# A change to a kernel

A Trainium2 kernel in raw Bass. Each change is traced through the code before it is run; then its result is given, and at the end why.

## The inputs

From the reference program:

~~~python
D_MODEL = 1024
BATCH = 1
SEQ = 1024
DEPTH = 1
CHUNK = 64
BLOCK = 128
N_META = 16
FRONT = BLOCK
META_START = FRONT - N_META
N_MIXERS = 3
SB_DIM = 128
SB_HEADS = D_MODEL // SB_DIM
DIFF_DIM = 128
DIFF_HEADS = D_MODEL // (2 * DIFF_DIM)
SWA_DIM = 64
SWA_Q_HEADS = D_MODEL // SWA_DIM
SWA_KV_HEADS = SWA_Q_HEADS // 8
SWA_GROUP = SWA_Q_HEADS // SWA_KV_HEADS
WINDOW = 128
WINDOW_CHUNKS = WINDOW // CHUNK
D_FF = 2816
ROPE_THETA = 10000.0
RMS_EPS = 1e-5
NEG = -1e30
HI = lax.Precision.HIGHEST
kernel_name = "hybrid_stickbreak_diff_swa_macaron"
_drawn_inputs = setup_inputs
def setup_inputs(seed: int = 0) -> dict:
    key = jax.random.key(seed)
    ks = jax.random.split(key, 19)
    n_sb = len(range(0, DEPTH, N_MIXERS))
    n_diff = len(range(1, DEPTH, N_MIXERS))
    n_swa = len(range(2, DEPTH, N_MIXERS))
    def normal(k, shape, scale):
        return scale * jax.random.normal(k, shape, jnp.float32)
    def gain(k, shape):
        return 1.0 + 0.02 * jax.random.normal(k, shape, jnp.float32)
    swa_cols = (SWA_Q_HEADS + 2 * SWA_KV_HEADS) * SWA_DIM
    return {
        "x": normal(ks[0], (BATCH, SEQ, D_MODEL), 1.0),
        "meta_tokens": normal(ks[1], (N_META, D_MODEL), 1.0),
        "ffn1_norm": gain(ks[2], (DEPTH, D_MODEL)),
        "ffn1_w_in": normal(ks[3], (DEPTH, D_MODEL, 2 * D_FF), D_MODEL ** -0.5),
        "ffn1_w_out": normal(ks[4], (DEPTH, D_FF, D_MODEL), D_FF ** -0.5),
        "mix_norm": gain(ks[5], (DEPTH, D_MODEL)),
        "ffn2_norm": gain(ks[6], (DEPTH, D_MODEL)),
        "ffn2_w_in": normal(ks[7], (DEPTH, D_MODEL, 2 * D_FF), D_MODEL ** -0.5),
        "ffn2_w_out": normal(ks[8], (DEPTH, D_FF, D_MODEL), D_FF ** -0.5),
        "sb_w_qkv": normal(ks[9], (n_sb, D_MODEL, 3 * SB_HEADS * SB_DIM), D_MODEL ** -0.5),
        "sb_w_o": normal(ks[10], (n_sb, SB_HEADS * SB_DIM, D_MODEL), D_MODEL ** -0.5),
        "diff_w_qkv": normal(ks[11], (n_diff, D_MODEL, 3 * DIFF_HEADS * 2 * DIFF_DIM), D_MODEL ** -0.5),
        "diff_lambda": normal(ks[12], (n_diff, 4, DIFF_DIM), 0.1),
        "diff_subln": gain(ks[13], (n_diff, 2 * DIFF_DIM)),
        "diff_w_o": normal(ks[14], (n_diff, DIFF_HEADS * 2 * DIFF_DIM, D_MODEL), D_MODEL ** -0.5),
        "swa_w_qkv": normal(ks[15], (n_swa, D_MODEL, swa_cols), D_MODEL ** -0.5),
        "swa_sinks": normal(ks[16], (n_swa, SWA_Q_HEADS), 0.5),
        "swa_w_o": normal(ks[17], (n_swa, SWA_Q_HEADS * SWA_DIM, D_MODEL), D_MODEL ** -0.5),
        "final_norm": gain(ks[18], (D_MODEL,)),
    }
def setup_inputs(seed=0):
    import zlib
    import numpy as np
    out = dict(_drawn_inputs(seed))
    spreads = {}
    factors = {'meta_tokens': 3.045,
     'ffn1_norm': 6.193,
     'mix_norm': 4.176,
     'ffn2_norm': 8.0,
     'final_norm': 2.901}
    for name, (base, spread) in spreads.items():
        noise = np.random.default_rng([zlib.crc32(name.encode()), seed]).standard_normal(out[name].shape)
        drawn = base * np.exp(spread * noise) if base else spread * noise
        out[name] = __import__('jax').numpy.asarray(drawn.astype(out[name].dtype))
    for name, factor in factors.items():
        out[name] = (out[name] * factor).astype(out[name].dtype)
    return out
~~~

## The kernel

This version passes the check below. Parts that the changes do not touch are left out, as marked.

~~~python
from contextlib import ExitStack
import concourse.bass as bass
from concourse import mybir
F32 = mybir.dt.float32
F32R = mybir.dt.float32r
ALU = mybir.AluOpType
ACT = mybir.ActivationFunctionType
P = 128
BANK = 512
FRAMES, META, D_MODEL = 1024, 16, 1024
TOKENS = FRAMES + META
KT = D_MODEL // P
# ... lines 13 to 15 left out
HK = KT // 2
HEADS = 8
EPS = 1e-5
Q_SCALE = float(P) ** -0.5
# ... lines 20 to 22 left out
FFN1, QKV, FFN2 = range(3)
HALF = (TOKENS // 2, TOKENS // 2, FRAMES // 2)
UNIT_CHUNKS = (2, 2, 1)
BLOCKS = (FF_TILES, 3 * HEADS // 2, FF_TILES)
UNITS = tuple(blocks - 1 for blocks in BLOCKS)
PRODUCTS = 7
TARGETS = "abcdadc"
SLOT_OF = (0, 1, 2, 3, 4, 5, 3)
UNIT_BANKS = ({"a": 0, "b": 6, "c": 2, "d": 4}, {"a": 4, "b": 0, "c": 6, "d": 2}, {"a": 1, "b": 2, "c": 3, "d": 5})
NORM_BANKS = ((6, 4), (0, 2), (2, 4))
# ... lines 33 to 43 stand in the diff
SLOT_FREE = {2: 5, 1: 6, 5: 7, 3: 8}
FIRST_WEIGHTS = (0, 4, 2, 1, 5, 3)
def hi_count(v, k):
    return SPLIT.index(v) * HK + k + 1
def over(u, v):
    return PRODUCTS * u + (MADE.index(v) if isinstance(u, int) and u == 0 else v) + 1
META_TILE = FRAMES // P
X_TILES = [range(0, 5), range(5, META_TILE + 1)]
TILES = META_TILE + 1
PAIR_ORDER = (3, 2, 1, 0)
BLOCK_STEPS = {6: [(6, 9)], 7: [(7, 9)], 4: [(4, 6), (6, 9)], 5: [(5, 9)],
               2: [(2, 5), (5, 9)], 3: [(3, 5), (5, 9)], 0: [(0, 3), (3, 6), (6, 9)], 1: [(1, 5), (5, 9)]}
STEPS = [(b, t0, t1) for pair in PAIR_ORDER for b in (2 * pair, 2 * pair + 1) for t0, t1 in BLOCK_STEPS[b]]
S = len(STEPS)
# ... lines 58 to 64 stand in the diff
VT_SLOTS = (5, 8, 11)
SPLIT_SLOTS = {3: ("k", 0), 5: ("k", 1), 7: ("q", 0), 9: ("q", 1)}
WO_SLOTS = {4: 0, 8: 1}
def step_cols(s):
    _, t0, t1 = STEPS[s]
    at, end = t0 * P, min(t1 * P, TOKENS)
    return at, end - at
def first_step(s):
    return s == 0 or STEPS[s - 1][0] != STEPS[s][0]
def last_step(s):
    return STEPS[s][2] == TILES
# ... lines 76 to 79 left out
def before(s):
    return s - 3 if s >= 3 else (-2, -1, -3)[s]
def row_before(s):
    row = ROW_OF[STEPS[s][0]]
    same = [t for t in range(S) if ROW_OF[STEPS[t][0]] == row and STEPS[t][0] != STEPS[s][0]]
    earlier = [t for t in same if t < s]
    return earlier[-1] if earlier else max(same) - S
MIX_SLOTS = [max(s for s in range(S) if pair_of(s) == place) + W_LAG for place in range(PAIRS)]
VT_HI_SLOTS = [s + 1 for s in VT_SLOTS]
V_PARTS = len(VT_ROUNDS) + 1
VT_NEEDED = (2, 3, 3, 4)
def score_at(s):
    return P if step_cols(s)[1] < 2 * P else 0
O_ORDER = [(1, dt) for dt in range(KT)] + [(0, dt) for dt in (4, 5, 0, 1, 2, 3, 6, 7)]
O_BANKS = (6, 7, 0, 1)
RING_FREE, INPUT_FREE, LATE_INPUT_FREE = 10, 12, 14
OUT_TILES = FRAMES // P
OUT_ORDER = [(t, half) for t in range(4) for half in range(2)] + [(t, half) for half in range(2) for t in range(4, 8)]
OUT_AT = {17: ((0, 0), (0, 1)), 20: ((1, 0), (1, 1)), 23: ((2, 0), (2, 1)), 25: ((3, 0), (3, 1)),
          29: ((4, 0), (5, 0)), 30: ((6, 0),), 31: ((7, 0), (4, 1), (5, 1), (6, 1), (7, 1))}
TOTAL_AT = {19: 0, 22: 1, 25: 2, 27: 3}
SCALE_AT = {20: 0, 23: 1, 26: 2, 28: 3}
def out_bank(t, half):
    return 2 * (t % 2) + half if t < 4 else 4 * half + t - 4
def wait(engine, semaphore, value):
    if isinstance(value, int) and value <= 0:
        return
    engine.wait_ge(semaphore, value)
def build(nc, x, meta, gains_in, w1_in, w1_out, w2_in, w2_out, w_qkv, w_o, g_final, out):
    ctx = ExitStack()
    with ctx:
        def sbuf(name, shape, dtype):
            return ctx.enter_context(nc.sbuf_tensor(name, shape, dtype))
        def sem(name):
            return ctx.enter_context(nc.semaphore(name))
        h = sbuf("h", [P, KT, TOKENS], F32)
        def plain(name, at, cols):
# ... lines 117 to 123 stand in the diff
        mask = sbuf("mask", [P, 3 * P], F32R)
        ident = sbuf("ident", [P, P], F32)
        ones = sbuf("ones", [P, P], F32)
# ... lines 127 to 129 left out
        zero = sbuf("zero", [P, 1], F32)
        psum = ctx.enter_context(nc.psum_tensor("psum", [P, 8, BANK], F32))
        hidden_dram = nc.dram_tensor("hidden", (FF_TILES * P, TOKENS), F32).ap()
        qkv_dram = nc.dram_tensor("qkv", (3 * HEADS * P, META + TOKENS), F32).ap()[:, META:]
        def piece(arena, at, *dims):
# ... lines 135 to 137 left out
            flat = arena[:, at:at + size]
# ... lines 139 to 142 left out
            if len(dims) == 4:
                return flat.rearrange("p (a b c d) -> p a b c d", a=dims[0], b=dims[1], c=dims[2])
            return flat
        def banks(n, at):
            if UNIT_CHUNKS[n] == 1:
                return psum[:, at, 0:HALF[n]]
            return psum[:, at:at + 2, 0:HALF[n] // 2]
        def flat(n, ap):
            return ap if UNIT_CHUNKS[n] == 1 else ap.rearrange("p (c w) -> p c w", c=UNIT_CHUNKS[n])
# ... lines 152 to 160 stand in the diff
            return banks(n, UNIT_BANKS[n][name])
        sq_half = [piece(scratch, 4112, 2, HALF[n]) for n in range(3)]
        raw_gu = piece(scratch, 0, 2, KT, P)
        a11, a12 = raw_gu[:, 0, 0:HK], raw_gu[:, 0, HK:KT]
        a21, a22 = raw_gu[:, 1, 0:HK], raw_gu[:, 1, HK:KT]
        s3 = piece(scratch, 2048, HK, P)
        s2 = piece(scratch, 2560, HK, P)
        xy, c22, g0, g1, u0 = (scratch[:, 3072 + 520 * j:3072 + 520 * (j + 1)] for j in range(5))
# ... lines 169 to 175 stand in the diff
        raw_wo = [piece(scratch, at, HEADS, P) for at in (5672, 6712)]
        out_tiles = piece(scratch, 0, 4, D_MODEL)
        gain_row = piece(scratch, 4096, D_MODEL)
        square_out = piece(scratch, 6144, 2, BANK)
        ring = piece(arena, 0, 6, 2, HK, P)
        def region(j):
            at = 6 * 1024 + (PRODUCTS - 1 - j) * 4160
# ... lines 183 to 197 left out
        def row_part(s, at, n):
            row = ROW_OF[STEPS[s][0]]
            at -= (TILES - ROW_TILES[row]) * P
            return rows[row][:, at:at + n]
        const_set = sem("const_set")
        gains_loaded = sem("gains_loaded")
        x_loaded = [sem(f"x_loaded{i}") for i in range(META_TILE + 1)]
        x_transposed = sem("x_transposed")
        h_low = sem("h_low")
        h_high = sem("h_high")
        norms = [{name: sem(f"norm{n}_{name}") for name in
                  ("squared", "summed", "root", "rstd", "un", "hi", "lo", "lo_pool")} for n in range(3)]
        ffns = [{name: sem(f"ffn{n}_{name}") for name in
                 ("p_loaded", "p_hi", "p_lo", "p_used", "p_gate", "p_up", "w_loaded", "mixed", "w_hi", "w_lo", "used", "x_copied", "y", "w", "c22", "c21", "c12",
                  "silu0", "stored") + (("silu1", "hid0", "hid1", "d_loaded", "h_loaded", "d_hi", "h_hi",
                                         "d_lo", "h_lo", "down", "added") if n != QKV else ())}
                for n in range(3)]
        zero_set = sem("zero_set")
        k_loaded, q_loaded, v_loaded = sem("k_loaded"), sem("q_loaded"), sem("v_loaded")
# ... lines 217 to 223 stand in the diff
        w_transposed, w_t_hi, w_t_lo = sem("w_transposed"), sem("w_t_hi"), sem("w_t_lo")
        mixed = sem("mixed")
        o_hi, o_lo = sem("o_hi"), sem("o_lo")
        wo_loaded = [sem(f"wo_loaded{i}") for i in range(2)]
        wo_hi, wo_lo = sem("wo_hi"), sem("wo_lo")
        o_grouped, o_added = sem("o_grouped"), sem("o_added")
        out_transposed = sem("out_transposed")
        out_squared = sem("out_squared")
        out_total = sem("out_total")
        out_root = sem("out_root")
        out_rstd = sem("out_rstd")
        out_scaled = sem("out_scaled")
        out_stored = [sem(f"out_stored{i}") for i in range(4)]
# ... lines 237 to 240 left out
        def lo_made(engine, n, v, k):
            if v in LO_BY_DVE[n]:
                engine.wait_ge(norms[n]["lo"], HK * LO_BY_DVE[n].index(v) + k + 1)
            else:
                engine.wait_ge(norms[n]["lo_pool"], HK * LO_BY_POOL[n].index(v) + k + 1)
        block = ctx.enter_context(nc.Block())
        @block.sync
        def _(sp_eng):
            def load_x(t):
                rows = META if t == META_TILE else P
                src = meta[:, :] if t == META_TILE else x[t * P:(t + 1) * P, :]
                sp_eng.dma_start(x_tiles[0:rows, t, :], src).then_inc(x_loaded[t], 16)
# ... lines 253 to 263 left out
            def load_weights(n, u):
# ... lines 265 to 268 left out
                sp_eng.wait_ge(s["w_lo"], PRODUCTS * u - 2)
                sp_eng.dma_start(raw_gu[:, 1], up).then_inc(s["w_loaded"], 16)
            def store_plain(n):
# ... lines 272 to 277 left out
                for done, count, tile, begin, src in parts_of:
                    rows = (qkv_dram if n == QKV else hidden_dram)[tile * P:(tile + 1) * P, begin:begin + half]
                    sp_eng.wait_ge(s[done], count)
                    sp_eng.dma_start(rows, src[:, 0:half]).then_inc(s["stored"], 16)
            def store_hidden(n, u):
                s, half = ffns[n], HALF[n]
                rows = hidden_dram[bass.ds((u + 1) * P, P), :]
                sp_eng.wait_ge(s["hid0"], u + 1)
                sp_eng.dma_start(rows[:, 0:half], u0[:, 0:half]).then_inc(s["stored"], 16)
                sp_eng.wait_ge(s["hid1"], u + 1)
                sp_eng.dma_start(rows[:, half:2 * half], c22[:, 0:half]).then_inc(s["stored"], 16)
            def store_qkv(u):
                s, half = ffns[QKV], HALF[QKV]
                for done, tile, begin, src in (("silu0", 0, half, g0), ("c22", BLOCKS[QKV], 0, g1),
                                               ("c21", BLOCKS[QKV], half, u0), ("c12", 0, 0, c22)):
                    rows = qkv_dram[bass.ds((u + 1 + tile) * P, P), begin:begin + half]
                    sp_eng.wait_ge(s[done], u + 1)
                    sp_eng.dma_start(rows, src[:, 0:half]).then_inc(s["stored"], 16)
# ... lines 296 to 299 left out
            def load_hidden(n, i):
                s = ffns[n]
                rows = hidden_dram[bass.ds(i * (2 * P), 2 * P), 0:2 * HALF[n]].rearrange("(t p) d -> p t d", p=P)
                sp_eng.dma_start(raw_h[:, :, 0:2 * HALF[n]], rows).then_inc(s["h_loaded"], 16)
            def ffn(n):
# ... lines 305 to 310 left out
                sp_eng.wait_ge(s["w_lo"], PRODUCTS * (UNITS[n] - 1) + 5)
                sp_eng.wait_ge(s["mixed"], 4 * UNITS[n])
# ... lines 313 to 329 left out
            def load_k(hd):
                rows_of = qkv_dram[bass.ds((hd + HEADS) * P, P), :]
                frames, metas = rows_of[:, META:], rows_of[:, 0:META]
                wait(sp_eng, k_lo, 2 * hd)
                sp_eng.dma_start(raw_k[:, 0:FRAMES], frames).then_inc(k_loaded, 16)
                sp_eng.dma_start(raw_k[:, FRAMES:], metas).then_inc(k_loaded, 16)
            def load_q(hd):
                frames = qkv_dram[bass.ds(hd * P, P), META:]
                wait(sp_eng, q_lo, 2 * hd)
                sp_eng.dma_start(raw_q, frames).then_inc(q_loaded, 16)
            def load_v(hd):
                rows_of = qkv_dram[bass.ds((hd + 2 * HEADS) * P, P), :]
                frames, metas = rows_of[:, META:], rows_of[:, 0:META]
                wait(sp_eng, v_transposed, len(VT_ROUNDS) * hd)
# ... lines 344 to 358 left out
            sp_eng.wait_ge(ffns[QKV]["stored"], 64 * UNITS[QKV])
# ... lines 360 to 370 left out
            sp_eng.wait_ge(w_transposed, S * HEADS)
# ... lines 372 to 378 left out
            for t in range(4, OUT_TILES):
                for half in range(2):
                    cols = slice(half * BANK, (half + 1) * BANK)
# ... lines 382 to 387 left out
        def _(pool):
# ... lines 389 to 398 left out
            def weight_lo(n, v, count):
                slot, source = ring[:, SLOT_OF[v]], (a11, s2, a21, s3, a12, a22, s2)[v]
                pool.wait_ge(ffns[n]["w_hi"], count)
                nc.gpsimd.tensor_tensor(slot[:, 1], source, slot[:, 0].bitcast(F32), ALU.subtract)\
                    .then_inc(ffns[n]["w_lo"], 1)
            def plain_weights(n):
                for i, (half, up) in enumerate(PLAIN_SLOT):
                    slot = ring[:, PLAIN_SLOT[half, up]]
                    pool.wait_ge(ffns[n]["p_hi"], i + 1)
                    nc.gpsimd.tensor_tensor(slot[:, 1], (a11, a12, a21, a22)[2 * half + up],
                                            slot[:, 0].bitcast(F32), ALU.subtract).then_inc(ffns[n]["p_lo"], 1)
            def rows_lo(n, v):
                for k in range(HK):
                    ins = inputs(n, v)
                    pool.wait_ge(norms[n]["hi"], hi_count(v, k))
                    if (n, v, k) == (FFN2, 4, HK - 1):
                        pool.wait_ge(o_grouped, LATE_INPUT_FREE + 1)
                    nc.gpsimd.tensor_tensor(flat(n, ins[:, 1, k]), part(n, PART_OF[v], k),
                                            flat(n, ins[:, 0, k].bitcast(F32)), ALU.subtract)\
                        .then_inc(norms[n]["lo_pool"], 1)
            def units(n):
                s = ffns[n]
                def mix(out, in0, in1, op):
                    nc.gpsimd.tensor_tensor(out, in0, in1, op).then_inc(s["mixed"], 1)
                plain_weights(n)
                if n == FFN1:
                    rows_lo(n, 0)
                pool.wait_ge(s["w_loaded"], 32)
                mix(s3, a11, a21, ALU.subtract)
# ... lines 428 to 430 left out
                mix(s2, a21, a11, ALU.subtract)
                weight_lo(n, 0, 1)
                weight_lo(n, 4, 2)
                if n != FFN1:
# ... lines 435 to 441 stand in the diff
                mix(s2, a12, s2, ALU.subtract)
                weight_lo(n, 5, 5)
                weight_lo(n, 3, 6)
                for at, v in enumerate((0, 6, 1, 2, 4, 5)):
                    weight_lo(n, v, 7 + at)
                with pool.Fori(1, UNITS[n] - 1) as u:
                    for at, v in enumerate((3, 0, 6, 1, 2, 4, 5)):
                        weight_lo(n, v, PRODUCTS * u + 6 + at)
            def last_weight_lo(n, v, count):
                slot = ring[:, SLOT_OF[v]]
                pool.wait_ge(ffns[n]["w_hi"], PRODUCTS * (UNITS[n] - 1) + count)
                nc.gpsimd.tensor_tensor(slot[:, 1], {3: s3, 6: s2}[v], slot[:, 0].bitcast(F32), ALU.subtract)\
                    .then_inc(ffns[n]["w_lo"], 1)
# ... lines 455 to 473 left out
            def split(name, part, hd, j):
                dst, src, half, done, lo = ((k[j], raw_k, TOKENS // 2, k_hi, k_lo) if name == "k" else
                                            (q[j], raw_q, FRAMES // 2, q_hi, q_lo))
                cols = slice(part * half, (part + 1) * half)
                pool.wait_ge(done, 2 * hd + part + 1)
                nc.gpsimd.tensor_tensor(dst[:, 1, cols], src[:, cols], dst[:, 0, cols].bitcast(F32), ALU.subtract)\
                    .then_inc(lo, 1)
            def split_wo(dt):
                pool.wait_ge(wo_hi, dt + 1)
                nc.gpsimd.tensor_tensor(wo[dt][:, 1], raw_wo[dt % 2], wo[dt][:, 0].bitcast(F32), ALU.subtract)\
                    .then_inc(wo_lo, 1)
            def head(hd, j, last=False):
# ... lines 486 to 493 stand in the diff
                        split_wo(WO_SLOTS[s])
            units(FFN1)
            down(FFN1)
# ... lines 497 to 506 stand in the diff
                    head(2 * i + 2 - j, j)
            head(HEADS - 1, 1, last=True)
            for dt in range(2, KT):
                split_wo(dt)
            units(FFN2)
            down(FFN2)
        @block.scalar
        def _(act):
            def take_high(c):
                for t in X_TILES[c]:
                    cols = META if t == META_TILE else P
                    act.wait_ge(x_transposed, t + 1)
                    src = psum[:, 2 * (t % 2) + 1, :].rearrange("p (k c) -> p k c", k=4)[:, :, 0:cols]
                    nc.scalar.activation(h[:, 4:8, t * P:t * P + cols], src, ACT.Copy).then_inc(h_high, 1)
                act.wait_ge(h_high, X_TILES[c][-1] + 1)
                act.wait_ge(h_low, X_TILES[c][-1] + 1)
            def split_rows(n, v):
                for k in range(HK):
# ... lines 525 to 532 stand in the diff
                        .then_inc(norms[n]["hi"], 1)
            def norm_halves(n, tile_ready, orders=(range(KT), range(KT))):
                s, half = norms[n], HALF[n]
                def square(c, kt, m):
                    wait(act, s["summed"], m - 1)
# ... lines 538 to 548 left out
                for c in range(2):
                    for at, kt in enumerate(orders[c]):
                        if n == FFN2 and KT * c + at == RING_FREE + 1:
                            plain_weights(n)
                        if (n, c, at) in ((QKV, 1, KT - 2), (FFN2, 1, HK)):
                            split_rows(n, 0)
                        if (n, c, at) == (FFN2, 1, KT - 2):
                            early_weights(n)
                            split_rows(n, 4)
                        tile_ready(c, kt)
                        square(c, kt, KT * c + at)
                    if n == FFN1 and c == 0:
                        plain_weights(n)
                    if n == FFN1 and c == 1:
                        split_rows(n, 0)
                    root(c)
                if n != FFN2:
                    split_rows(n, 4)
                if n == FFN1:
                    early_weights(n)
            def weight_hi(n, v):
                source = (a11, s2, a21, s3, a12, a22, s2)[v]
                nc.scalar.activation(ring[:, SLOT_OF[v], 0], source, ACT.Copy).then_inc(ffns[n]["w_hi"], 1)
            def early_weights(n):
# ... lines 573 to 575 left out
            def plain_weights(n):
                s = ffns[n]
                if n == FFN2:
                    act.wait_ge(o_grouped, RING_FREE)
                act.wait_ge(s["p_loaded"], 32)
                for half, up in PLAIN_SLOT:
                    nc.scalar.activation(ring[:, PLAIN_SLOT[half, up], 0], (a11, a12, a21, a22)[2 * half + up], ACT.Copy)\
                        .then_inc(s["p_hi"], 1)
            def units(n):
                s, half = ffns[n], HALF[n]
                ffn, last_unit = n != QKV, UNITS[n] - 1
                def product_over(u, v):
# ... lines 588 to 597 stand in the diff
                    if ffn:
                        nc.scalar.activation(flat(n, g0[:, 0:half]), target(n, "a"), ACT.Silu).then_inc(s["silu0"], 1)
                    else:
                        act.wait_ge(s["stored"], 64 * u + 64)
                        nc.scalar.activation(flat(n, g0[:, 0:half])[:, ::-1, ::-1], target(n, "a"), ACT.Copy)\
                            .then_inc(s["silu0"], 1)
                def silu_second(u):
                    act.wait_ge(s["c12"], u + 1)
# ... lines 606 to 613 stand in the diff
                    else:
                        nc.scalar.activation(out[:, ::-1, ::-1], bank, ACT.Copy).then_inc(s["p_gate"], 1)
                def first_weight(v):
                    if SLOT_OF[v] in SLOT_FREE:
                        act.wait_ge(s["p_used"], SLOT_FREE[SLOT_OF[v]])
                    weight_hi(n, v)
                def first_unit():
                    split_rows(n, 7)
                    plain_gate(0)
                    split_rows(n, 6)
                    split_rows(n, 2)
# ... lines 625 to 636 stand in the diff
                    weight_hi(n, 0)
                    act.wait_ge(s["mixed"], 4)
                    product_over(0, 3)
# ... lines 640 to 646 left out
                def unit(u, last):
                    act.wait_ge(s["used"], PRODUCTS * u)
# ... lines 649 to 672 left out
            def down_hi(n, i, j):
                s = ffns[n]
                act.wait_ge(s["d_loaded"], 16 * i + 16)
                nc.scalar.activation(wd[j][:, 0], raw_d, ACT.Copy).then_inc(s["d_hi"], 1)
# ... lines 677 to 681 left out
            def down(n):
                s = ffns[n]
                downs = KT * (len(ALL_CHUNKS) if n == FFN1 else len(FRAME_CHUNKS))
                act.wait_ge(s["used"], PRODUCTS * (UNITS[n] - 1) + 4)
# ... lines 686 to 704 left out
            def split(name, part, hd, j):
                dst, src, half, loaded, count, hi = ((k[j], raw_k, TOKENS // 2, k_loaded, 32, k_hi) if name == "k" else
                                                     (q[j], raw_q, FRAMES // 2, q_loaded, 16, q_hi))
                cols = slice(part * half, (part + 1) * half)
                act.wait_ge(loaded, count * (hd + 1))
                nc.scalar.activation(dst[:, 0, cols], src[:, cols], ACT.Copy).then_inc(hi, 1)
            def split_wo(dt):
                if dt < 4:
                    act.wait_ge(scored, S * (HEADS - 1 if dt < 2 else HEADS))
# ... lines 714 to 718 left out
                nc.scalar.activation(wo[dt][:, 0], raw_wo[dt % 2], ACT.Copy).then_inc(wo_hi, 1)
            def transposed_hi(t, hd):
                block, t0, t1 = STEPS[t]
                place = pair_of(t)
                act.wait_ge(w_transposed, S * hd + t + 1)
                wait(act, mixed, PAIRS * hd + place - 1)
                dst = w_t[place % 2][:, 0, t0 - block // 2 * 2:t1 - block // 2 * 2, odd(t) * P:(odd(t) + 1) * P]
                src = psum[:, WT_BANKS[t % 2], 0:(t1 - t0) * P].rearrange("p (t c) -> p t c", c=P)
                nc.scalar.activation(dst, src, ACT.Copy).then_inc(w_t_hi, 1)
# ... lines 728 to 741 left out
            def head(hd, j, first=False, last=False):
                for s in range(S):
# ... lines 744 to 749 left out
                            mix_hi(place, hd)
                    if s in VT_HI_SLOTS:
                        take_v(VT_HI_SLOTS.index(s), hd)
# ... lines 753 to 763 stand in the diff
                        split_wo(WO_SLOTS[s])
            def take_v(r, hd):
                t0, t1 = VT_ROUNDS[r]
                whole = min(t1, META_TILE)
                act.wait_ge(v_transposed, len(VT_ROUNDS) * hd + r + 1)
                wait(act, mixed, PAIRS * hd)
                src = psum[:, VT_BANK, 0:(whole - t0) * P].rearrange("p (t d) -> p t d", d=P)
                nc.scalar.activation(v[:, 0, t0:whole, :], src, ACT.Copy).then_inc(v_hi, 1)
                if t1 > META_TILE:
# ... lines 773 to 779 stand in the diff
            head(0, 0, first=True)
            with act.Fori(0, HEADS // 2 - 1) as i:
                for j in (1, 0):
# ... lines 783 to 793 left out
            def square_out_of(t, half):
                m = OUT_ORDER.index((t, half))
                act.wait_ge(out_transposed, m + 1)
                wait(act, out_squared, m - 1)
                nc.scalar.activation(square_out[:, m % 2, :], psum[:, out_bank(t, half), :], ACT.Square,
                                     accum_out=stats[:, t, half:half + 1]).then_inc(out_squared, 1)
            def root_out_of(t):
                act.wait_ge(out_total, t + 1)
                nc.scalar.activation(stats[:, t, 3:4], stats[:, t, 2:3], ACT.Sqrt, scale=1.0 / D_MODEL,
                                     bias=eps[:, 0:1]).then_inc(out_root, 1)
            act.wait_ge(ffns[FFN2]["h_lo"], FF_PAIRS)
# ... lines 805 to 817 left out
        def _(dve):
            nc.vector.memset(eps[:], EPS).then_inc(zero_set, 1)
            nc.vector.memset(zero[:], 0.0).then_inc(zero_set, 1)
            for t in range(META_TILE + 1):
                cols = META if t == META_TILE else P
                dve.wait_ge(x_transposed, t + 1)
                src = psum[:, 2 * (t % 2), :].rearrange("p (k c) -> p k c", k=4)[:, :, 0:cols]
                nc.vector.tensor_copy(h[:, 0:4, t * P:t * P + cols], src).then_inc(h_low, 1)
# ... lines 826 to 829 left out
            def rows(n, name):
                (kt, c), half = ROWS[name], HALF[n]
                dve.wait_ge(norms[n]["rstd"], c + 1)
                for k in range(HK):
                    nc.vector.scalar_tensor_tensor(out=part(n, name, k),
                                                   in0=flat(n, h[:, kt + k, c * half:(c + 1) * half]),
                                                   scalar=gains[:, n, kt + k:kt + k + 1],
                                                   in1=banks(n, NORM_BANKS[n][c]),
                                                   op0=ALU.mult, op1=ALU.mult).then_inc(norms[n]["un"], 1)
            def combine(n, name, in0, in1, over_split=None):
                for k in range(HK):
                    dve.wait_ge(norms[n]["un"], STEPS_TO[name] - HK + k + 1)
                    if over_split is not None:
                        lo_made(dve, n, over_split, k)
                    nc.vector.tensor_tensor(part(n, name, k), part(n, in0, k), part(n, in1, k), ALU.subtract)\
# ... lines 845 to 850 stand in the diff
                                            flat(n, ins[:, 0, k].bitcast(F32)), ALU.subtract)\
                        .then_inc(norms[n]["lo"], 1)
            def combinations(n):
                def plain_up(c):
                    f, half = ffns[n], HALF[n]
                    dve.wait_ge(f["p_used"], 4 + 4 * c)
                    if n == QKV:
                        out, bank = flat(n, (u0, g1)[c][:, 0:half]), target(n, "cd"[c])
                        nc.vector.tensor_copy(out[:, ::-1, ::-1], bank).then_inc(f["p_up"], 1)
                    else:
                        dve.wait_ge(f["p_gate"], c + 1)
                        nc.vector.tensor_tensor(flat(n, (u0, c22)[c][:, 0:half]), flat(n, (g0, g1)[c][:, 0:half]),
                                                target(n, "cd"[c]), ALU.mult).then_inc(f["p_up"], 1)
                rows(n, "B12")
                rows(n, "B22")
# ... lines 866 to 876 stand in the diff
            def add_share(n, chunks, i, c, dt):
                (at, cols), m = chunks[c], c * KT + dt
                dve.wait_ge(ffns[n]["down"], KT * len(chunks) * i + m + 1)
                nc.vector.scalar_tensor_tensor(out=h[:, dt, at:at + cols], in0=psum[:, 4 + m % 4, 0:cols],
                                               scalar=0.5, in1=h[:, dt, at:at + cols],
                                               op0=ALU.mult, op1=ALU.add).then_inc(ffns[n]["added"], 1)
            def units(n):
                s, half = ffns[n], HALF[n]
                ffn, last_unit = n != QKV, UNITS[n] - 1
                def add(out, in0, bank, done, reverse=False):
# ... lines 887 to 889 left out
                    nc.vector.tensor_tensor(dst, flat(n, in0[:, 0:half]), target(n, bank), ALU.add).then_inc(s[done], 1)
                def mix(out, in0, in1, op):
                    nc.vector.tensor_tensor(out, in0, in1, op).then_inc(s["mixed"], 1)
                def product_over(u, v):
                    dve.wait_ge(s["used"], over(u, v))
                def unit(u, last):
# ... lines 896 to 907 left out
                    if not last:
                        dve.wait_ge(s["w_loaded"], 32 * u + 64)
                        dve.wait_ge(s["w_lo"], PRODUCTS * u + 6)
# ... lines 911 to 914 left out
                        dve.wait_ge(s["w_lo"], PRODUCTS * u + 8)
                        mix(s2, a21, a11, ALU.subtract)
                    product_over(u, 5)
                    if ffn:
# ... lines 919 to 921 left out
                        nc.vector.tensor_tensor(u0[:, 0:half], g0[:, 0:half], u0[:, 0:half], ALU.mult).then_inc(s["hid0"], 1)
                    else:
                        add(u0, xy, "d", "c21", reverse=True)
                    if not last:
                        dve.wait_ge(s["w_lo"], PRODUCTS * u + 11)
# ... lines 927 to 933 left out
                    else:
                        dve.wait_ge(s["c22"], u + 1)
# ... lines 936 to 953 left out
            def take_v(r, hd):
# ... lines 955 to 960 left out
                if t1 > META_TILE:
                    at = (META_TILE - t0) * P
                    nc.vector.tensor_tensor(v[0:META, 1, META_TILE, :], psum[0:META, VT_BANK, at:at + P],
                                            v[0:META, 0, META_TILE, :].bitcast(F32), ALU.subtract).then_inc(v_lo, 1)
            def transposed_lo(t, hd):
# ... lines 966 to 968 left out
                dve.wait_ge(w_t_hi, S * hd + t + 1)
# ... lines 970 to 972 left out
            def mix_lo(place, hd):
                cols = slice(PAIR_ORDER[place] * 2 * P, (PAIR_ORDER[place] + 1) * 2 * P)
                bank = MIX_BANKS[place % 2]
# ... lines 976 to 981 left out
                nc.vector.tensor_tensor(dst, src, hi.bitcast(F32), ALU.subtract).then_inc(o_lo, 1)
# ... lines 983 to 988 left out
            def head(hd, first=False):
                for s in range(S):
                    if not first:
# ... lines 992 to 994 left out
                    for place in range(PAIRS):
                        if MIX_SLOTS[place] + 1 == s:
                            mix_lo(place, hd)
# ... lines 998 to 1005 stand in the diff
                            dve.wait_ge(w_transposed, S * hd + row_before(s) + 1)
                        begin = 1.0
# ... lines 1008 to 1014 stand in the diff
                cols = slice((1 - chunk) * BANK, (2 - chunk) * BANK)
                dve.wait_ge(o_grouped, n + 1)
                nc.vector.tensor_tensor(h[:, dt, cols], psum[:, O_BANKS[n % 4], :][:, ::-1], h[:, dt, cols], ALU.add)\
# ... lines 1018 to 1032 left out
            dve.wait_ge(ffns[QKV]["used"], PRODUCTS * UNITS[QKV])
# ... lines 1034 to 1044 left out
                add_output(n)
            for n in range(KT, 2 * KT):
                if n == KT + 3:
                    reciprocal(FFN2, 0)
                if n == KT + 4:
                    rows(FFN2, "B11")
                if n == KT + 5:
                    rows(FFN2, "B21")
                add_output(n)
            reciprocal(FFN2, 1)
            combinations(FFN2)
            units(FFN2)
            down(FFN2, FRAME_CHUNKS)
            def total(t):
                dve.wait_ge(out_squared, OUT_ORDER.index((t, 1)) + 1)
                nc.vector.tensor_tensor(stats[:, t, 2:3], stats[:, t, 0:1], stats[:, t, 1:2], ALU.add)\
                    .then_inc(out_total, 1)
            def scale_rows(t):
# ... lines 1063 to 1069 left out
                for half in range(2):
                    cols = slice(half * BANK, (half + 1) * BANK)
                    nc.vector.scalar_tensor_tensor(out=out_tiles[:, t % 4, cols], in0=psum[:, out_bank(t, half), :],
                                                   scalar=stats[:, t, 3:4], in1=gain_row[:, cols],
                                                   op0=ALU.mult, op1=ALU.mult).then_inc(out_scaled, 1)
            def last_turns():
                s, groups = ffns[FFN2], 2 * KT * (FF_PAIRS - 2)
                for q in range(4 * KT):
                    at, dt = q // (2 * KT) * BANK, q % KT
                    dve.wait_ge(s["down"], groups + q + 1)
                    nc.vector.scalar_tensor_tensor(out=h[:, dt, at:at + BANK], in0=psum[:, 4 + dt % 4, :],
                                                   scalar=0.5, in1=h[:, dt, at:at + BANK],
                                                   op0=ALU.mult, op1=ALU.add).then_inc(s["added"], 1)
# ... lines 1083 to 1093 left out
        def _(pe):
# ... lines 1095 to 1099 left out
            def transpose_x(c):
                for t in X_TILES[c]:
                    rows = META if t == META_TILE else P
# ... lines 1103 to 1111 left out
            def sums(n, c, ats=range(KT)):
                s, bank = norms[n], NORM_BANKS[n][c]
                for at in ats:
# ... lines 1115 to 1117 left out
                    cols = half // parts_of
# ... lines 1119 to 1123 left out
            def units(n):
                s = ffns[n]
                cols = HALF[n] // UNIT_CHUNKS[n]
                def multiply(v, kts):
# ... lines 1128 to 1134 left out
                    if kts[-1] == HK - 1:
                        last.then_inc(s["used"], 1)
                def plain_unit():
# ... lines 1138 to 1141 left out
                    for i, ((half, up), v, name) in enumerate(PLAIN):
# ... lines 1143 to 1145 left out
                        elif i == 4:
                            pe.wait_ge(norms[n]["un"], STEPS_TO["B22"] + HK)
# ... lines 1148 to 1155 left out
                        last.then_inc(s["p_used"], 1)
                def first_unit():
                    for v in MADE:
                        pe.wait_ge(s["w_lo"], {0: 1, 4: 2, 2: 3, 1: 4, 5: 5, 3: 6, 6: 8}[v])
                        if v in (0, 1):
                            pe.wait_ge(s["p_gate"], v + 1)
                        elif v in (2, 3):
                            pe.wait_ge(s["p_up"], v - 1)
# ... lines 1164 to 1167 left out
                        else:
                            pe.wait_ge(s["c22"], 1)
# ... lines 1170 to 1172 left out
                def unit(u):
                    pe.wait_ge(s["w_lo"], PRODUCTS * u)
                    pe.wait_ge(s["silu0"], u)
                    multiply(0, range(HK))
                    pe.wait_ge(s["w_lo"], PRODUCTS * u + 2)
                    pe.wait_ge(s["y"], u)
                    multiply(1, range(HK))
                    pe.wait_ge(s["w_lo"], PRODUCTS * u + 3)
                    wait(pe, s["c12"], u)
                    multiply(2, range(HK))
                    pe.wait_ge(s["w_lo"], PRODUCTS * u + 6)
                    wait(pe, s["c21"], u)
# ... lines 1185 to 1189 left out
                    if isinstance(u, int) and u == UNITS[n] - 1:
                        pe.wait_ge(s["w_lo"], PRODUCTS * UNITS[n])
                    else:
                        pe.wait_ge(s["w_lo"], PRODUCTS * u + 8)
                    pe.wait_ge(s["c22"], u + 1)
# ... lines 1195 to 1200 left out
            def down_phase(n, chunks):
                s, adds = ffns[n], KT * len(chunks)
                def down(i, j, c, norm=None):
                    at, cols = chunks[c]
# ... lines 1205 to 1221 left out
                pe.wait_ge(s["c21"], UNITS[n])
# ... lines 1223 to 1236 left out
            def transpose_out(t, half):
# ... lines 1238 to 1242 left out
                elif t >= 4 and half == 0:
                    pe.wait_ge(s["added"], 2 * KT * FF_PAIRS - HK)
# ... lines 1245 to 1339 left out
            def output_group(n):
                chunk, dt = O_ORDER[n]
                cols = slice(chunk * BANK, (chunk + 1) * BANK)
# ... lines 1343 to 1393 left out
~~~

## The check

Each version is built for the chip and then run in the instruction-level simulator with its race detector on. The run must end, and the outputs must be finite and agree with the reference within bounds. A version can fail by a data race, a semaphore race, a deadlock, NaN or inf, wrong values, a read of memory that it has not written, or a refusal by the build. The simulator fills memory that was never written with NaN and refuses most reads of bytes that still belong to an earlier tile.

## Change 1, to the kernel above

~~~diff
--- before.py
+++ after.py
@@ -33,11 +33,11 @@
 PART_OF = ("B11", "T2", "T1", "T3", "B21", "T4", "B22", "B12")
 MADE = (0, 4, 2, 3, 1, 5, 6)
 SPLIT = (0, 4, 7, 6, 2, 3, 1, 5)
-REGION_OF = ((0, 1, 2, 3, 4, 5, 6, 1), (4, 6, 0, 2, 5, 1, 3, 6), (0, 1, 3, 4, 2, 5, 6, 1))
+REGION_OF = ((0, 1, 2, 3, 4, 5, 6, 3), (4, 6, 0, 2, 5, 1, 3, 2), (0, 1, 3, 4, 2, 5, 6, 4))
 STEPS_TO = {"B11": 0, "B21": 4, "B12": 8, "B22": 12, "T1": 16, "T3": 20, "T2": 24, "T4": 28}
 ROWS = {"B11": (0, 0), "B21": (HK, 0), "B12": (0, 1), "B22": (HK, 1)}
-LO_BY_DVE = ((4, 6, 3, 1, 5), (6, 3, 1, 5), (6, 3, 1, 5))
-LO_BY_POOL = ((0, 7, 2), (0, 4, 7, 2), (0, 4, 7, 2))
+LO_BY_DVE = ((4, 6, 2, 3, 1, 5), (6, 2, 3, 1, 5), (6, 2, 3, 1, 5))
+LO_BY_POOL = ((0, 7), (0, 4, 7), (0, 4, 7))
 PLAIN = (((0, 0), 0, "a"), ((1, 0), 0, "c"), ((0, 1), 4, "a"), ((1, 1), 4, "c"),
          ((0, 0), 7, "b"), ((1, 0), 7, "d"), ((0, 1), 6, "b"), ((1, 1), 6, "d"))
 PLAIN_SLOT = {(0, 0): 2, (0, 1): 5, (1, 0): 1, (1, 1): 3}
@@ -58,7 +58,6 @@
 PAIRS = len(PAIR_ORDER)
 ROW_AT, ROW_TILES = (0, 9 * P, 17 * P), (9, 8, 4)
 ROW_OF = {6: 2, 7: 0, 4: 1, 5: 2, 2: 0, 3: 1, 0: 0, 1: 1}
-BETA_AT = (7736, 2688, 3088)
 SCORE_BANKS, WT_BANKS, MIX_BANKS, VT_BANK = (0, 1, 2), (3, 4), (5, 6), 7
 T_LAG, SPLIT_LAG, W_LAG = 3, 4, 6
 VT_ROUNDS = ((6, 9), (2, 6), (0, 2))
@@ -117,7 +116,7 @@
             with nc.sbuf_tensor(name + "_at", [P, at], F32), nc.sbuf_tensor(name, [P, cols], F32) as there:
                 return there
         plain_x = plain("plain_x", 6 * 1024, (META_TILE + 1) * D_MODEL)
-        plain_regions = {j: plain(f"plain{j}", 6 * 1024 + (PRODUCTS - 1 - j) * 4160, 4160) for j in range(1, 6)}
+        plain_regions = {j: plain(f"plain{j}", 6 * 1024 + (PRODUCTS - 1 - j) * 4160, 4160) for j in (1, 5, 6)}
         arena = sbuf("arena", [P, 35392], F32R)
         scratch = sbuf("scratch", [P, 8320], F32)
         ident_r = sbuf("ident_r", [P, P], F32R)
@@ -152,9 +151,7 @@
         def part(n, name, k):
             if name in ("B11", "T1"):
                 return flat(n, scratch[:, 5672 + k * HALF[n]:5672 + (k + 1) * HALF[n]])
-            if name == "B21":
-                return flat(n, (xy, c22, u0, scratch[:, 7752:])[k][:, 0:HALF[n]])
-            v, low = {"B12": (3, 1), "T3": (3, 1), "B22": (5, 0), "T2": (5, 0), "T4": (5, 1)}[name]
+            v, low = {"B21": (1, 0), "B12": (1, 1), "T3": (1, 1), "B22": (5, 0), "T2": (5, 0), "T4": (5, 1)}[name]
             at = (low * HK + k) * HALF[n]
             return flat(n, plain_regions[REGION_OF[n][v]][:, at:at + HALF[n]])
         def target(n, name):
@@ -169,7 +166,6 @@
         raw_d = piece(scratch, 0, 2, D_MODEL)
         raw_h = piece(scratch, 5672, 2, TOKENS)
         rows = [scratch[:, at:at + tiles * P] for at, tiles in zip(ROW_AT, ROW_TILES)]
-        beta = [scratch[:, at:at + cols] for at, cols in zip(BETA_AT, (BANK, 400, 400))]
         raw_v = piece(scratch, 3592, TOKENS)
         raw_k = piece(scratch, 5672, TOKENS)
         raw_q = piece(scratch, 6712, FRAMES)
@@ -217,7 +213,6 @@
         k_hi, k_lo, q_hi, q_lo = sem("k_hi"), sem("k_lo"), sem("q_hi"), sem("q_lo")
         v_transposed, v_hi, v_lo = sem("v_transposed"), sem("v_hi"), sem("v_lo")
         scored = sem("scored")
-        broken = sem("broken")
         kept = sem("kept")
         left = sem("left")
         weights = sem("weights")
@@ -435,7 +430,6 @@
                     rows_lo(n, 0)
                     rows_lo(n, 4)
                 rows_lo(n, 7)
-                rows_lo(n, 2)
                 weight_lo(n, 2, 3)
                 weight_lo(n, 1, 4)
                 pool.wait_ge(s["w_lo"], 4)
@@ -486,8 +480,15 @@
                 for s in range(S):
                     at, n = step_cols(s)
                     row = row_part(s, at, n)
+                    behind = row_part(s, at + 1, n)
                     pool.wait_ge(left, S * hd + s + 1)
-                    nc.gpsimd.tensor_tensor(row, beta[s % 3][:, 0:n], row, ALU.mult).then_inc(weights, 1)
+                    if first_step(s):
+                        key = row[:, 0:1]
+                        nc.gpsimd.tensor_tensor(key, key, key, ALU.subtract)
+                        row, behind = row[:, 1:], behind[:, 1:]
+                    else:
+                        pool.wait_ge(weights, S * hd + s)
+                    nc.gpsimd.tensor_tensor(row, row, behind, ALU.subtract).then_inc(weights, 1)
                     if s in SPLIT_SLOTS and not last:
                         split(*SPLIT_SLOTS[s], hd + 1, 1 - j)
                     if s in WO_SLOTS and last:
@@ -497,10 +498,10 @@
             units(QKV)
             last_weight_lo(QKV, 3, 6)
             last_weight_lo(QKV, 6, 7)
+            for part_of in (("k", 0), ("k", 1), ("q", 0), ("q", 1)):
+                split(*part_of, 0, 0)
             pool.wait_ge(ffns[QKV]["w_lo"], PRODUCTS * UNITS[QKV])
             nc.gpsimd.memset(scratch[:, 0:21 * P], 0.0).then_inc(const_set, 1)
-            for part_of in (("k", 0), ("k", 1), ("q", 0), ("q", 1)):
-                split(*part_of, 0, 0)
             head(0, 0)
             with pool.Fori(0, HEADS // 2 - 1) as i:
                 for j in (1, 0):
@@ -525,8 +526,10 @@
                     act.wait_ge(norms[n]["un"], STEPS_TO[PART_OF[v]] + k + 1)
                     if n == FFN2 and v in (0, 4):
                         act.wait_ge(o_grouped, INPUT_FREE if v == 0 else LATE_INPUT_FREE)
+                    elif v == 3:
+                        act.wait_ge(ffns[n]["p_used"], 6)
                     elif v == 1:
-                        act.wait_ge(ffns[n]["p_used"], 6)
+                        act.wait_ge(norms[n]["un"], STEPS_TO["T4"] + k + 1)
                     elif v == 5:
                         lo_made(act, n, 1, k)
                     nc.scalar.activation(flat(n, inputs(n, v)[:, 0, k]), part(n, PART_OF[v], k), ACT.Copy)\
@@ -588,10 +591,7 @@
                     act.wait_ge(s["used"], over(u, v))
                 def copy_x(u):
                     product_over(u, 0)
-                    if isinstance(u, int) and u == 0:
-                        act.wait_ge(s["p_up"], 2)
-                    else:
-                        act.wait_ge(s["c12"], u)
+                    wait(act, s["c12"], u)
                     nc.scalar.activation(flat(n, xy[:, 0:half]), target(n, "a"), ACT.Copy).then_inc(s["x_copied"], 1)
                 def first_out(u):
                     product_over(u, 4)
@@ -606,8 +606,6 @@
                     nc.scalar.activation(g1[:, 0:half], g1[:, 0:half], ACT.Silu).then_inc(s["silu1"], 1)
                 def plain_gate(c):
                     act.wait_ge(s["p_used"], 3 + 4 * c)
-                    if n == QKV and c == 1:
-                        act.wait_ge(norms[n]["un"], STEPS_TO["T4"] + HK)
                     out, bank = flat(n, (g0, (g1 if ffn else c22))[c][:, 0:half]), target(n, "ab"[c])
                     if ffn:
                         nc.scalar.activation(out, bank, ACT.Silu).then_inc(s["p_gate"], 1)
@@ -625,12 +623,12 @@
                     act.wait_ge(s["mixed"], 3)
                     first_weight(2)
                     first_weight(1)
-                    split_rows(n, 3)
                     plain_gate(1)
                     first_weight(5)
                     first_weight(3)
+                    copy_x(0)
+                    split_rows(n, 3)
                     split_rows(n, 1)
-                    copy_x(0)
                     split_rows(n, 5)
                     first_out(0)
                     act.wait_ge(s["w_loaded"], 64)
@@ -753,11 +751,7 @@
                     at, n = step_cols(s)
                     bank = psum[:, SCORE_BANKS[s % 3], score_at(s):score_at(s) + n]
                     act.wait_ge(scored, S * hd + s + 1)
-                    if not (first and before(s) < 0):
-                        act.wait_ge(weights, S * hd + before(s) + 1)
-                    nc.scalar.activation(beta[s % 3][:, 0:n], bank, ACT.Sigmoid, scale=Q_SCALE).then_inc(broken, 1)
-                    act.wait_ge(broken, S * hd + s + 1)
-                    nc.scalar.activation(bank, beta[s % 3][:, 0:n], ACT.Copy, scale=-1.0, bias=1.0).then_inc(kept, 1)
+                    nc.scalar.activation(bank, bank, ACT.Sigmoid, scale=-Q_SCALE).then_inc(kept, 1)
                     if s in SPLIT_SLOTS and not last:
                         split(*SPLIT_SLOTS[s], hd + 1, 1 - j)
                     if s in WO_SLOTS and last:
@@ -773,7 +767,7 @@
                     at = (META_TILE - t0) * P
                     nc.scalar.activation(v[0:META, 0, META_TILE, :], psum[0:META, VT_BANK, at:at + P], ACT.Copy)\
                         .then_inc(v_hi, 1)
-            act.wait_ge(ffns[QKV]["used"], PRODUCTS * UNITS[QKV])
+            act.wait_ge(ffns[QKV]["used"], PRODUCTS * (UNITS[QKV] - 1) + 3)
             nc.scalar.preload_act_table(ACT.Sigmoid)
             for part_of in (("k", 0), ("k", 1), ("q", 0), ("q", 1)):
                 split(*part_of, 0, 0)
@@ -845,6 +839,8 @@
                         .then_inc(norms[n]["un"], 1)
             def rows_lo(n, v):
                 for k in range(HK):
+                    if v == 1:
+                        lo_made(dve, n, 3, k)
                     ins = inputs(n, v)
                     dve.wait_ge(norms[n]["hi"], hi_count(v, k))
                     nc.vector.tensor_tensor(flat(n, ins[:, 1, k]), part(n, PART_OF[v], k),
@@ -866,11 +862,12 @@
                 rows_lo(n, 6)
                 combine(n, "T1", "B12", "B11", over_split=0)
                 combine(n, "T3", "B22", "B12", over_split=7)
+                plain_up(0)
+                rows_lo(n, 2)
+                dve.wait_ge(ffns[n]["w_lo"], 4)
+                rows_lo(n, 3)
                 combine(n, "T2", "B22", "T1", over_split=6)
                 combine(n, "T4", "B21", "T2")
-                dve.wait_ge(norms[n]["un"], STEPS_TO["T4"] + HK)
-                plain_up(0)
-                rows_lo(n, 3)
                 plain_up(1)
                 rows_lo(n, 1)
                 rows_lo(n, 5)
@@ -998,8 +995,7 @@
                     if s in VT_HI_SLOTS:
                         take_v(VT_HI_SLOTS.index(s), hd)
                     at, n = step_cols(s)
-                    keep = n - 1 if last_step(s) else n
-                    bank = psum[:, SCORE_BANKS[s % 3], score_at(s):score_at(s) + keep]
+                    bank = psum[:, SCORE_BANKS[s % 3], score_at(s):score_at(s) + n]
                     dve.wait_ge(kept, S * hd + s + 1)
                     if first_step(s):
                         if not (first and row_before(s) < 0):
@@ -1008,7 +1004,7 @@
                     else:
                         dve.wait_ge(left, S * hd + s)
                         begin = row_part(s, at, 1)
-                    nc.vector.tensor_tensor_scan(row_part(s, at + 1, keep), bank, zero[:, 0:1].to_broadcast([P, keep]),
+                    nc.vector.tensor_tensor_scan(row_part(s, at + 1, n), bank, zero[:, 0:1].to_broadcast([P, n]),
                                                  begin, ALU.mult, ALU.add).then_inc(left, 1)
             def add_output(n):
                 chunk, dt = O_ORDER[n]
~~~

### Trace

1. The hunks, in order.
- `REGION_OF`: v7 shares v3's region (3, 2, 4 by norm) instead of v1's. `LO_BY_DVE` gains v2 and `LO_BY_POOL` loses it.
- `BETA_AT`, `beta` and `broken` go.
- `plain_regions` covers 1, 5, 6.
- `part`: B21 leaves scratch for the low half of v1's region; B12/T3 take its high half.
- Pool: `rows_lo(n, 2)` leaves. `head` forms weights as a difference of neighbours. The first splits move ahead of the memset.
- ACT: v3 waits `p_used` 6; v1 waits T4; `copy_x(0)` moves and loses `p_up`; one wait leaves `plain_gate`; one Sigmoid in place; the wait before head 0 drops to `+ 3`.
- DVE: v1's lo waits for v3's lo; `plain_up(0)`, lo 2 and lo 3 move up; the scan writes all `n` columns.

2. Semaphore indices. DVE issues lo in the order (4), 6, 2, 3, 1, 5, matching both forms of `LO_BY_DVE`. Pool issues 0, (4), 7. `lo_made(..., 3, k)` for FFN1 needs 4*3+k+1, reached by v3's own lo. The counts agree.

3. Is v7 still read when v3 overwrites it? PLAIN entries 4 and 5 use v7, and ACT waits `p_used` 6. Lo 3 follows hi 3. Ordered.

4. Within v1's region, hi k lands on B21 k, whose last DVE reader is T4 k. ACT waits `STEPS_TO["T4"] + k + 1`. Pool's lo 4 (QKV, FFN2) also reads B21; ACT runs `copy_x(0)` first, which needs product 0, issued by PE after the plain unit that used v4's lo. Lo 1 lands on T3, and `lo_made(dve, n, 3, k)` orders that. T3 over B12 keeps `over_split=7`. These reuses close.

5. Does `copy_x(0)` overwrite live data in xy? xy no longer holds B21, so the removed `p_up` wait no longer matters for xy. `copy_x` reads bank "a" after product 0, a PE write that `used` orders.

6. Attention arithmetic. The scan gives R[i+1] = keep[i]*R[i], so R[i]-R[i+1] = R[i]*(1-keep[i]), the former weight. Sigmoid with scale `-Q_SCALE` gives keep. The first key was a masked diagonal with weight 0; `key - key` gives 0 provided its old content is finite, and `memset(scratch[:, 0:21 * P], 0.0)` precedes it on Pool. Row ends: row 0 reaches index 1040 of 1152; row 1 reaches 912 of 1024; row 2 reaches 400 of 512. All are inside.

7. Middle steps, for example block 4 with steps (4,6), (6,9). Pool on the first step reads R at column 768 as `behind`; the second step overwrites column 768 only after `pool.wait_ge(weights, S * hd + s)`. DVE's scan writes from 769 and only reads 768. The difference's output starts at its own first input, so each element is read before it is replaced. The key and the following difference touch disjoint columns. Another block's use of the row is held by `w_transposed`.

8. Memset after the splits: formerly `k_lo`/`q_lo` implied that it had finished; now a scan could start earlier unless DVE waits on `const_set`. DVE's lines just before head 0 are left out, so this stays undecided.

9. ACT's lower wait before head 0: `first_out` of the last unit already waits for product 4, hence `used` at least 7u+5. The place of `k[0]` is left out, but region 0 (v2 in QKV) would be free by then.

10. Who owns B21's new bytes when DVE writes them? The rows are not all written in `combinations`: during the attention output DVE runs `if n == KT + 5: rows(FFN2, "B21")`, before `add_output(13)`. The preceding `add_output(12)` waited `o_grouped` 13. `rows` itself waits only `rstd` 1. In scratch this was outside the arena; now it is region 1: 6144+(6-1)*4160 = 26944, so 26944..28992 for four pieces of 512.

11. What does the arena hold there at that time? The `wo` definitions are left out, but a printed guard locates one. Pool's `if (n, v, k) == (FFN2, 4, HK - 1): pool.wait_ge(o_grouped, LATE_INPUT_FREE + 1)` waits for 15, while hi 4 and lo 4 k=0..2 get by on 14. Group index 14 in `O_ORDER` is (0, 6), the last use of `wo[6]`. FFN2's v4 is region 2, at 22784, and its lo k=3 is 22784+7*512 = 26368..26880. So the extra wait indicates that `wo[6]` meets 26368..26880 but not the 512 columns below it.

12. Size of `wo[6]`: hi and lo of `HEADS`*P give 2*8*128 = 2048 columns. Taken as one contiguous piece starting at or after 26368 and before 26880, it ends between 28416 and 28928. It therefore covers 26944..28416, which B21 k=0, 1 and most or all of k=2 now write. The start 26624 would fit packing after `wo[2]`, `wo[3]`, but the conclusion does not need it.

13. Could another order close this? DVE issues B21 with only groups 0..12 known complete; group 14 still has to read `wo[6]`. PE is not held by the B21 rows, and no printed line makes DVE wait for 15 before them. Group 14 may be in flight or still ahead. B11, written one turn earlier, remains in scratch and is harmless. The Trainium skill says engines run independently and only semaphores order them, so a DVE write and a PE read of `wo[6]` are unordered.

14. The same move puts QKV's B21 and B12 into region 6 (6144..10304). If its early rows are also written during FFN1's `down`, the down weights there may conflict; those lines are left out. For FFN1, region 1 starts at 26944, clear of `plain_x`, which ends at 15360.

15. Weighing: the local rewrites close by their waits. The new home of B21 in FFN2 is not matched by a later `o_grouped` wait, and the printed guard places `wo[6]` there. The unordered access exists on every schedule, whatever values result. The memset question is only possible. The forecast is a data race between DVE's `rows(FFN2, "B21")` and PE's output group for dt 6, with the unseen arena layout as the remaining doubt.

Verdict before the run: it fails with a data race (chance of passing: 23 in 100).

### Result

The version failed with a data race.

~~~text
RaceCondition: Single-core race (core 0)
READ(arena) without proper synchronization with prior op WRITE(plain1) which is DVE instruction #1112, but this READ is only synchronized with DVE instructions through #1105.
Prior Instruction I-3589 : DVE TensorScalarPtr out=[dt.float32@plain1_set+512:[[4160, 128], [1, 512]]] in=[dt.float32@h_set+5200:[[8320, 128], [1, 512]], dt.float32@gains_set+21:[[24, 128], [1, 1]], dt.float32@psum_set+1024:[[4096, 128], [1, 512]]] op0=AluOpType.mult reverse0=False op1=AluOpType.mult reverse1=False apply_transpose=False is_tensor_scalar_addr=False is_scalar_tensor_tensor=True is_tensor_tensor_scan=False negate_second_output=False  update:S[norm2_un]++1
Current Instruction I-8583 :  PE Matmult out=[dt.float32@psum_set:[[4096, 128], [1, 512]]] in=[dt.float32r@arena_set+6144:[[35392, 128], [1, 512]], dt.float32r@arena_set+27680:[[35392, 128], [1, 128]]] start_tensor_calc=False stop_tensor_calc=False tile_size=(128, 128) tile_position=(0, 0) 
~~~

## Trying a fix

Steps 10 to 13 found it: the write at `plain1`+512 is B21 k=1, arena 27456..27968; PE reads 27680..27808, bank 0, group 14. B21 must follow group 15 too, since `wo[7]` likely adjoins `wo[6]`; ACT's `split_rows(n, 4)` then belongs before square 15.

~~~diff
--- before.py
+++ after.py
@@ -558,4 +558,5 @@
                         if (n, c, at) == (FFN2, 1, KT - 2):
                             early_weights(n)
+                        if (n, c, at) == (FFN2, 1, KT - 1):
                             split_rows(n, 4)
                         tile_ready(c, kt)
@@ -1045,7 +1046,6 @@
                 if n == KT + 4:
                     rows(FFN2, "B11")
-                if n == KT + 5:
-                    rows(FFN2, "B21")
                 add_output(n)
+            rows(FFN2, "B21")
             reciprocal(FFN2, 1)
             combinations(FFN2)
~~~

After `add_output(15)` DVE has seen `o_grouped` 16, so no output weight is still read. The order of `un` and `hi` counts is unchanged. A cycle could arise if ACT held square 14 for B21 while PE wanted it before group 15; with the split before square 15, which itself needs that group's sum, this cannot happen. Bank 2 must keep its norm until the later rows; the plain unit's wait on `un` likely covers that. Later FFN2 reuse remains the doubt. Chance of passing: 82 in 100.

The patched version passed the check.

The run confirms that the race is gone, in the simulator, not on a chip. The patch cures the fault and gives up overlap of the B21 rows with groups 13 to 15. Group 14 follows from bank 0 in the message, from `O_BANKS[n % 4]` in `add_output`, and from DVE's earlier wait for `o_grouped` 13, which rules out the earlier groups on that bank. That `wo[7]` adjoins `wo[6]` and that square 15 needs group 15 rest on left-out lines. The ACT hunk, a precaution, was not tested alone. The `LATE_INPUT_FREE` waits are now redundant.

## Why change 1 failed

The deciding rule is the message's, and the Trainium skill's architecture page agrees: engines run in parallel, synchronize only through semaphores, and unsynced access to one memory is a real hazard. Before change 1 the early `rows(FFN2, "B21")` was safe because B21 lay in `scratch`, apart from the output weights in the arena. A chip could multiply overwritten weights (not run).

The trace in hindsight. Steps 10 to 13 decided it, inferring `wo[6]` from the wait for `LATE_INPUT_FREE + 1`; the message's address fits that placement. Step 12's aside does not fit: "The start 26624 would fit packing". 27680-26624 = 1056 is not a multiple of 128, while an operand block of the contiguous piece assumed there starts at a multiple of 128 from its base; a start of 32 modulo 128, such as 26656, fits. The conclusion did not use it.

Step 12 rested on the left-out `wo` layout, and step 9 on the left-out place of `k[0]`. Steps 8 and 14 left doubts about the memset and QKV's early rows. The patched version keeps both arrangements, so the simulator accepts them; that settles nothing about a chip.

To carry over. When a temporary moves from scratch into a shared arena, find every early writer of it, and check that the waits that come before it, directly or through a chain, order it after the last earlier reader of the bytes it now takes, even if the waits on the later consumers already cover that reader.
